# A change to a kernel

A Trainium2 kernel in raw Bass. Each change is traced through the code before it is run; then its result is given, and at the end why.

## The inputs

From the reference program:

~~~python
D_MODEL = 1024
BATCH = 1
SEQ = 128
DEPTH = 2
DEC_BATCH = 1
DEC_SEQ = 512
PAST_LEN = 128
GRID_W = 64
N_EVEN = (DEPTH + 1) // 2
N_ODD = DEPTH // 2
N_MOD = 6
RMS_EPS = 1e-6
ROPE_THETA = 10000.0
NEG_INF = -1e30
Q_BLOCK = 128
CONV_DIM = 512
CONV_W = 3
HEAD_DIM_B = 64
N_HEADS_B = 8
N_KV_B = 2
WINDOW = 128
BAND_BLOCK = 128
EVEN_IN = 3 * CONV_DIM + (N_HEADS_B + 2 * N_KV_B) * HEAD_DIM_B
EVEN_OUT = CONV_DIM + N_HEADS_B * HEAD_DIM_B
N_HEADS_C = 8
Q_LORA = 384
KV_LORA = 256
NOPE_C = 64
ROPE_C = 32
V_DIM_C = 64
MLA_SCALE = (NOPE_C + ROPE_C) ** -0.5
CHUNK = 128
N_GROUPS_D = 4
GROUP_DIM_D = 128
D_D = N_GROUPS_D * GROUP_DIM_D
ODD_IN = Q_LORA + KV_LORA + ROPE_C + 2 * D_D
ODD_OUT = N_HEADS_C * V_DIM_C + D_D
PEER_HEADS = 8
PEER_DK = 256
N_KEYS = 128
N_EXPERTS = N_KEYS * N_KEYS
PEER_TOPK = 16
PEER_BLOCK = 128
kernel_name = "hybrid_diffusion_prefix_step"
~~~

The reference program's inputs, by name, type and shape:

~~~text
x_prompt: float32 [1, 128, 1024]
x_sample: float32 [1, 512, 1024]
cache_attn_k: float32 [1, 1, 128, 2, 64]
cache_attn_v: float32 [1, 1, 128, 2, 64]
cache_mla_ckv: float32 [1, 1, 128, 256]
cache_mla_krope: float32 [1, 1, 128, 32]
c: float32 [1, 1024]
c_ctx: float32 [1024]
w_mod: float32 [2, 1024, 6144]
b_mod: float32 [2, 6144]
g_norm1: float32 [2, 1024]
g_norm2: float32 [2, 1024]
ev_w_in: float32 [1, 1024, 2304]
ev_conv_w: float32 [1, 3, 512]
ev_sink: float32 [1, 8]
ev_w_out: float32 [1, 1024, 1024]
od_w_in: float32 [1, 1024, 1696]
od_g_qnorm: float32 [1, 384]
od_w_uq: float32 [1, 384, 768]
od_g_kvnorm: float32 [1, 256]
od_w_ukv: float32 [1, 256, 1024]
od_g_sgu: float32 [1, 512]
od_w_spatial: float32 [1, 4, 128, 128]
od_b_spatial: float32 [1, 4, 128]
od_w_out: float32 [1, 1024, 1024]
peer_wq: float32 [2, 1024, 2048]
peer_subkeys: float32 [2, 8, 2, 128, 128]
peer_u: float32 [2, 16384, 1024]
peer_v: float32 [2, 16384, 1024]
g_final: float32 [1024]
~~~

## The kernel

This version passes the check below. Parts that the changes do not touch are left out, as marked.

~~~python
import concourse.bass as bass
from concourse import mybir
from contextlib import ExitStack
P = 128
D, KD = 1024, 8
NP_TOK, NL_TOK = 128, 512
T, NT = 640, 5
HALF = 320
NKEY, PICKS = 128, 128
NH = 8
EPS = 1e-6
SCALE_B, SCALE_C = 64.0 ** -0.5, 96.0 ** -0.5
SPLIT = 8
GROUP = 4
NEG = -1.0e30
def plan():
    chunks, products = [], []
    def add(layer, kind, n, made=1, size=1024, together=False):
        first = len(products)
# ... lines 20 to 39 left out
CHUNKS, PRODUCTS = plan()
# ... lines 41 to 44 left out
def build(nc, a):
    F, R, U32, BF = mybir.dt.float32, mybir.dt.float32r, mybir.dt.uint32, mybir.dt.bfloat16
    ALU, ACT, AX = mybir.AluOpType, mybir.ActivationFunctionType, mybir.AxisListType
    ctx = ExitStack()
    with ctx:
# ... lines 50 to 52 left out
        end = [base]
        def at(name, shape, off, dt=F):
            return nc.alloc_sbuf_tensor_at(name, shape, dt, offset=off)
        def sb(name, shape, dt=F):
            size = 4
            for n in shape[1:]:
                size *= n
            if dt == BF:
                size //= 2
            off = end[0]
            end[0] += (size + 31) // 32 * 32
            return at(name, shape, off, dt)
        def sem(name):
            return ctx.enter_context(nc.semaphore(name))
        x = sb("x", [P, KD, T])
        act_at = end[0]
        a_hi = sb("a_hi", [P, KD, T], R)
        a_lo = sb("a_lo", [P, KD, T], R)
        w_hi = sb("w_hi", [P, SPLIT, 1024], R)
        w_in = sb("w_in", [P, SPLIT, 1024])
        w_lo = at("w_lo", [P, SPLIT, 1024], end[0] - SPLIT * 4096, R)
        ident = sb("ident", [P, P])
        ones = sb("ones", [P, P])
        iota = sb("iota", [P, P])
# ... lines 77 to 82 stand in the diff
        g_norm = sb("g_norm", [P, 5, KD])
        gain = sb("gain", [P, 4, KD, 2])
        mod_v = sb("mod_v", [P, 3, 2])
        sink = sb("sink", [P, NH])
        conv_w = sb("conv_w", [P, 4, 3])
        g_small = sb("g_small", [P, 5])
# ... lines 89 to 94 stand in the diff
        picks = at("picks", [P, 3, NT, PICKS], tmp_at)
        a_out_at = end[0]
# ... lines 97 to 103 stand in the diff
        u_pad = at("u_pad", [P, 648], work + 26624)
        gate_c = at("gate_c", [P, T], work + 29216)
# ... lines 106 to 121 left out
        cq_lo = at("cq_lo", [P, 3, T], act_at + 7680, R)
        ckv_hi = at("ckv_hi", [P, 2, 768], act_at + 15360, R)
# ... lines 124 to 134 stand in the diff
        cand = at("cand", [P, NH, 16, 16], work + 40960)
        top_v = at("top_v", [P, 16, 16], work + 49152)
        top_i = at("top_i", [P, 16, 16], work + 50176, U32)
        top_f = at("top_f", [P, 16, 16], work + 51200)
        best = at("best", [P, NH, 16], work + 52224)
# ... lines 140 to 153 stand in the diff
        const1_in, cache_in, cache1_in = sem("const1_in"), sem("cache_in"), sem("cache1_in")
        raw_in = [sem(f"raw_in{i}") for i in range(SPLIT)]
        hi_done, lo_done, slot_ready = sem("hi_done"), sem("lo_done"), sem("slot_ready")
        made = sem("made")
        taken = [sem(f"taken{i}") for i in range(2)]
        mod_in = [sem(f"mod_in{i}") for i in range(8)]
        mod_b_in = [sem(f"mod_b_in{i}") for i in range(2)]
        x_in, ones_in, c_cols_in, c_ready = sem("x_in"), sem("ones_in"), sem("c_cols_in"), sem("c_ready")
        mod_pe_used = sem("mod_pe_used")
        mod_used, silu_ready = sem("mod_used"), sem("silu_ready")
        mod_v_in = [sem(f"mod_v_in{i}") for i in range(3)]
        mod_v_used, mod_v_sum, c_in = sem("mod_v_used"), sem("mod_v_sum"), sem("c_in")
# ... lines 166 to 172 left out
        pt_done, pt_ready, pv_done, pv_read = sem("pt_done"), sem("pt_ready"), sem("pv_done"), sem("pv_read")
        state_out = sem("state_out")
        mix_done, mix_read, vv_ready = sem("mix_done"), sem("mix_read"), sem("vv_ready")
        conv_ready, ss_ready, ss_inv, ss_root = sem("conv_ready"), sem("ss_ready"), sem("ss_inv"), sem("ss_root")
        lat_norm, lat_hi, lat_lo, kr_ready = sem("lat_norm"), sem("lat_hi"), sem("lat_lo"), sem("kr_ready")
        sc_done, sc_read = sem("sc_done"), sem("sc_read")
        subk_in = sem("subk_in")
        shifted, exp_done, picks_ready = sem("shifted"), sem("exp_done"), sem("picks_ready")
        turned, turned_read = sem("turned"), sem("turned_read")
        hot_ready, hot_used, gate_read = sem("hot_ready"), sem("hot_used"), sem("gate_read")
        gates_out = [sem(f"gates_out{i}") for i in range(2)]
# ... lines 184 to 198 stand in the diff
        WQ = {l: product_at(l, "wq") for l in range(2)}
        UM = {l: product_at(l, "u") for l in range(2)}
# ... lines 201 to 203 left out
        UC = {l: chunk_at(l, "u") for l in range(2)}
        VC = {l: chunk_at(l, "v") for l in range(2)}
        PIECES = 2
        A_EARLY = EARLY * SPLIT // 2
        A_LATE = (NKEY - EARLY * SPLIT) // 4
# ... lines 209 to 215 stand in the diff
        def local(b):
            lo, hi = max(1, b - 1), min(4, b + 1)
# ... lines 218 to 226 left out
        def wait(eng, s, value):
            if not isinstance(value, int) or value > 0:
                eng.wait_ge(s, value)
        def has_taken(eng, m):
            eng.wait_ge(taken[m % 2], m // 2 + 1)
# ... lines 232 to 239 stand in the diff
            layer, kind, i, size = CHUNKS[n][:4]
            if kind in ("u", "v"):
# ... lines 242 to 254 left out
        def _(sp):
# ... lines 256 to 269 left out
            for l in range(2):
# ... lines 271 to 281 left out
                with sp.Fori(0, BODIES) as i:
                    for u in range(SPLIT):
                        slot = (UC[l] + u) % SPLIT
                        sp.wait_ge(made, UM[l] - SPLIT + 1 + u + SPLIT * i)
                        sp.dma_start(landing(slot),
                                     a["u"][l, bass.ds(SPLIT * i + u, 1)].rearrange("o p n -> (o p) n"))\
                          .then_inc(raw_in[slot], 16)
                def load_values(c, u):
                    slot = (VC[l] + u) % SPLIT
                    sp.dma_start(landing(slot), a["v"][l, bass.ds(c, 1)].rearrange("o p n -> (o p) n"))\
                      .then_inc(raw_in[slot], 16)
                def load_ag(c, u):
# ... lines 294 to 308 stand in the diff
                    sp.wait_ge(*last_use(VC[l] + u - SPLIT))
                    load_values(u, u)
# ... lines 311 to 323 stand in the diff
                            sp.wait_ge(mod_v_used, u + 1 - 3 + 3 * i)
                            sp.dma_start(w_mod_v[:, u], a["w_mod"][1, bass.ds(u + 3 * i, 1)]
                                         .rearrange("o p n -> (o p) n")).then_inc(mod_v_in[u], 16)
            for k in range(KD):
                sp.wait_ge(y_ready, k + 1)
                sp.dma_start(a["y"][:, k, :], y[:, k, :]).then_inc(y_out, 16)
            sp.wait_ge(y_out, 16 * KD)
            sp.wait_ge(state_out, 16 * 4)
        @block.gpsimd
        def _(pool):
            def low(n, slot, size):
                pool.wait_ge(hi_done, n + 1)
                pool.tensor_tensor(w_lo[:, slot, 0:size], landing(slot, size),
                                   w_hi[:, slot, 0:size].bitcast(F), ALU.subtract).then_inc(lo_done, 1)
            def split_chunk(n):
                slot, size = n % SPLIT, CHUNKS[n][3]
                pool.wait_ge(raw_in[slot], 16 * (n // SPLIT + 1))
                pool.tensor_copy(w_hi[:, slot, 0:size], landing(slot, size)).then_inc(hi_done, 1)
                low(n, slot, size)
            def split_loop(first, start):
                with pool.Fori(start, BODIES) as i:
                    for u in range(SPLIT):
                        n = first + u
                        pool.wait_ge(raw_in[n % SPLIT], 16 * (n // SPLIT + 1) + 16 * i)
# ... lines 348 to 359 stand in the diff
                pe.wait_ge(lo_done, PRODUCTS[m][4] + 1)
                if m >= 2:
                    pe.wait_ge(taken[m % 2], m // 2)
                return acc[m % 2], PRODUCTS[m][4] % SPLIT
            def linear_step(out, w, width, k, kt, hi, lo, n, off=0):
                wh = w_hi[:, w, off + k * width:off + (k + 1) * width]
                wl = w_lo[:, w, off + k * width:off + (k + 1) * width]
# ... lines 367 to 369 left out
            def linear(out, w, width, kt, hi, lo, n, off=0):
                for k in range(kt):
                    mm = linear_step(out, w, width, k, kt, hi, lo, n, off)
                return mm
            def by_feature(m, width=P, kt=KD, hi=a_hi, lo=a_lo, cols=HALF, off=0):
                bank, w = begin(m)
# ... lines 376 to 406 left out
            def norm_sum(k, tiles=KD):
                i = norms[0]
                if k == 0 and i:
                    pe.wait_ge(var_ready, i)
                q = SQ[i] + k
                pe.wait_ge(sq_ready, q + 1)
                for h in range(2):
                    mm = pe.matmul(aux[0][:, h, 0:HALF], ones[:], tmp[:, q % 2, h * HALF:(h + 1) * HALF],
                                   start=(k == 0), stop=(k == tiles - 1), skip_group_check=True)
                mm.then_inc(sq_used, 1)
                if k == tiles - 1:
                    norms[0] += 1
# ... lines 419 to 516 left out
            def experts(l):
                def expert(m0, w, split_value, taken_value, beside=0, between=None):
# ... lines 519 to 521 left out
                    for h in range(2):
                        n = slice(h * HALF, (h + 1) * HALF)
                        for k in range(KD):
                            mm = linear_step(acc[m0 % 2][:, h, 0:HALF], w, P, k, KD, a_hi, a_lo, n)
                            if h == 1 and k == KD - 1:
                                mm.then_inc(made, 1)
                            if KD * h + k in spots:
                                between()
                with pe.Fori(0, EARLY) as i:
                    for u in range(SPLIT):
                        expert(UM[l] + u, (UC[l] + u) % SPLIT, UC[l] + u + 1 + SPLIT * i,
                               (UM[l] + u) // 2 + (SPLIT // 2) * i)
# ... lines 534 to 546 stand in the diff
                    for j in range(4):
                        tok = (4 * q + j) % 8
                        for part in range(3):
                            mm = pe.matmul(aux[(q % 4) // 2][:, q % 2, j * P:(j + 1) * P], one_a[:, tok, :],
                                           one_b[:, tok, part, :], start=(part == 0), stop=(part == 2))
                    mm.then_inc(hot_used, 1)
                def late(i):
                    for k in range(2):
# ... lines 555 to 603 stand in the diff
                         weights=lambda t, k: t[:, first:first + 4, k * P:(k + 1) * P])
            for m in range(IN[1], IN[1] + 10):
# ... lines 606 to 611 left out
            for t in range(NT):
# ... lines 613 to 615 left out
                for g in range(4):
                    out = aux[1][:, t % 2, g * P:(g + 1) * P]
                    pe.matmul(out, vv[:, t, g * P:(g + 1) * P], ws_t[:, g, :], start=True, stop=False)
                    mm = pe.matmul(out, ones[0:1, :], b_s[:, g, :], start=False, stop=True)
# ... lines 620 to 696 left out
        def _(act):
# ... lines 698 to 809 left out
                    take(m, halves(tmp[:, i % 2, :]), feature(m))
            def experts(l):
# ... lines 812 to 821 stand in the diff
                def early(i):
# ... lines 823 to 830 left out
                gate_in = picks[:, 2, :, :]
                act.activation(gate_in, gate_in, ACT.Exp).then_inc(exp_done, 1)
# ... lines 833 to 840 stand in the diff
                def store_gates(k, piece, first_token):
                    keys = slice(NKEY // PIECES * piece, NKEY // PIECES * (piece + 1))
                    act.dma_start(a["gate_s"][l, keys, :, bass.ds(first_token, 32)].rearrange("e p t -> p e t"),
                                  gates[k][:, keys, :]).then_inc(gates_out[k], 16)
                def late(i):
                    for k in range(2):
                        q = 0
                        for u in range(SPLIT):
                            c = SPLIT * (EARLY + k) + BRIDGE + u
                            m0 = UM[l] + c
# ... lines 851 to 894 stand in the diff
            root()
# ... lines 896 to 986 left out
        def _(dve):
# ... lines 988 to 993 left out
            def step(ins):
                note(ins)
                settle()
# ... lines 997 to 1015 left out
            def add_to_x(k, l, row, banks, free):
                parts = [(slice(0, P), banks[0][:, 0:P], 0), (slice(P, HALF), banks[0][:, P:HALF], 1),
                         (slice(HALF, T), banks[1][:, 0:HALF], 1)]
                for i, (cols, src, c) in enumerate(parts):
                    ins = dve.scalar_tensor_tensor(x[:, k, cols], src, mod[:, l, KD * row + k, c:c + 1],
# ... lines 1021 to 1053 left out
            def gains(n):
                row = (1, 4)[n % 2]
                step(dve.scalar_tensor_tensor(gain[:, n], mod[:, n // 2, KD * row:KD * row + KD, :], 1.0,
                                              g_norm[:, n, :].unsqueeze(2).to_broadcast([P, KD, 2]),
# ... lines 1058 to 1063 stand in the diff
            dve.wait_ge(lo_ready, KD)
            tile = FIRST_MOD
# ... lines 1066 to 1099 left out
            for u in range(NUNIT + 3):
# ... lines 1101 to 1110 left out
                if u < NUNIT:
# ... lines 1112 to 1117 left out
                    if b > 0:
                        note(ins)
                        skip = P * (local(b)[0] - b)
                        ins = dve.scalar_tensor_tensor(s_sb[:, u % 4, P:n], s_bank(u)[:, P:n], SCALE_B,
# ... lines 1122 to 1145 left out
            def top16(heads, values, indices, data):
                for half in range(2):
# ... lines 1148 to 1153 left out
                    settle()
                    if half == 0:
# ... lines 1156 to 1161 stand in the diff
                    top16(16, top_v, top_i, lambda h: scores[:, t, h, :])
                    step(dve.tensor_copy(top_f[:], top_i[:]))
                    side = [v[:].rearrange("p (h s) k -> p h s k", s=2) for v in (top_v, top_f)]
# ... lines 1165 to 1177 left out
                    gate = picks[:, 2, t, :].rearrange("p (h k) -> p h k", h=NH)
                    ins = dve.tensor_tensor(gate, best[:], best[:, :, 0:1].to_broadcast([P, NH, 16]),
# ... lines 1180 to 1183 left out
                dve.wait_ge(exp_done, l + 1)
                every = picks[:, 2, :, :].rearrange("p t (h k) -> p (t h) k", h=NH)
# ... lines 1186 to 1207 stand in the diff
                                one_b[:, tok % 8], iota_b[:].unsqueeze(1).to_broadcast([P, 3, NKEY]),
                                picks_t[:, 1, column], picks_t[:, 2:5, column].to_broadcast([P, 3, NKEY]),
# ... lines 1210 to 1218 stand in the diff
                    dve.tensor_tensor(p_raw[:, k % 2, :], ag[:, k % 4, 0, :], ag[:, k % 4, 1, :], ALU.mult)\
                       .then_inc(p_made, 1)
# ... lines 1221 to 1232 stand in the diff
                                                 op0=ALU.mult, op1=ALU.add, accum_out=mod_v[:, s, c:c + 1])\
                           .then_inc(mod_v_sum, 1)
# ... lines 1235 to 1273 stand in the diff
            route(0)
            experts(0)
# ... lines 1276 to 1279 left out
            dve.wait_ge(ss_ready, NT)
            step(dve.tensor_scalar(ss[:, 0:NT], ss[:, 0:NT], 1.0 / 512, EPS, ALU.mult, ALU.add))
            dve.reciprocal(ss[:, 0:NT], ss[:, 0:NT]).then_inc(ss_inv, 1)
# ... lines 1283 to 1295 left out
            for n in range(NT):
# ... lines 1297 to 1305 left out
                for src, cols in parts:
                    ins = dve.tensor_tensor(lo[:, k, cols], src, hi[:, k, cols].bitcast(F), ALU.subtract)
# ... lines 1308 to 1349 left out
           "iota": np.tile(np.arange(NKEY, dtype=f), (P, 1))}
# ... lines 1351 to 1376 left out
    def chunks(w, n=None):
# ... lines 1378 to 1441 left out
        args[name] = nc.dram_tensor(name, (2, NKEY, P, T), f32, kind="Internal").ap()
# ... lines 1443 to 1450 left out
~~~

## The check

Each version is built for the chip and then run in the instruction-level simulator with its race detector on. The run must end, and the outputs must be finite and agree with the reference within bounds. A version can fail by a data race, a semaphore race, a deadlock, NaN or inf, wrong values, a read of memory that it has not written, or a refusal by the build. The simulator fills memory that was never written with NaN and refuses most reads of bytes that still belong to an earlier tile.

## Change 1, to the kernel above

~~~diff
--- before.py
+++ after.py
@@ -77,6 +77,7 @@
         iota_b = sb("iota_b", [P, P], BF)
         mask = sb("mask", [P, 384])
         perm = sb("perm", [P, P])
+        rope_at = end[0]
         rope = sb("rope", [P, 2, NL_TOK])
         mod = sb("mod", [P, 2, 48, 2])
         b_mod = sb("b_mod", [P, 2, 48])
@@ -89,6 +90,7 @@
         stat = sb("stat", [P, 4, 8])
         ss = sb("ss", [P, 8])
         c_cols = sb("c_cols", [P, KD, 2])
+        tok = sb("tok", [P, 1])
         tmp_at = end[0]
         tmp = sb("tmp", [P, 2, T])
         rstd = sb("rstd", [P, T])
@@ -97,7 +99,7 @@
         a_out = sb("a_out", [P, 2, T])
         work = end[0]
         room = base + slab_bytes - work
-        assert room >= 54304, room
+        assert room >= 62464, room
         y = at("y", [P, KD, T], work)
         kT = at("kT", [P, 768], work + 20480)
         vt = at("vt", [P, 6, P], work + 23552)
@@ -124,11 +126,10 @@
         ckv_lo = at("ckv_lo", [P, 2, 768], act_at + 21504, R)
         k_head = at("k_head", [96, 2, 768], act_at + 27648)
         q_head = at("q_head", [96, 2, T], act_at + 33792)
-        c_all = at("c_all", [P, 2, D], work + 36416)
+        c_all = at("c_all", [P, 2, D], work + 54272)
         w_mod = at("w_mod", [P, 8, D], work)
         w_mod_b = at("w_mod_b", [P, 2, D], work + 44608)
-        c_all_v = at("c_all_v", [P, 2, D], work + 37888)
-        w_mod_v = at("w_mod_v", [P, 3, D], work + 25600)
+        w_mod_v = at("w_mod_v", [P, 3, D], work + 40960)
         unread = at("unread", [P, D], a_out_at)
         scores = at("scores", [P, NT, 16, NKEY], work)
         subk = at("subk", [P, 16, NKEY], work + 40960)
@@ -140,14 +141,23 @@
         place = at("place", [P, NH, 16], work + 52736, U32)
         part_i = at("part_i", [P, NH, 16], work + 53248, U32)
         part_f = at("part_f", [P, NH, 16], work + 53760)
-        g_sum = at("g_sum", [P, NH], work + 54272)
         gates = [at(f"gates{i}", [P, NKEY, 32], work + 16384 * i) for i in range(2)]
         one_a = at("one_a", [P, 8, NKEY], work + 32768, BF)
         one_b = at("one_b", [P, 8, 3, NKEY], work + 34816, BF)
         picks_t = at("picks_t", [P, 5, T], work + 40960)
         part_b = at("part_b", [P, T], work + 32768, BF)
-        ag = at("ag", [P, 4, 2, T], work)
-        p_raw = at("p_raw", [P, 2, T], work + 20480)
+        ag = at("ag", [P, 4, 2, NL_TOK], work)
+        p_raw = at("p_raw", [P, 2, NL_TOK], work + 16384)
+        p_his = at("p_his", [P, SPLIT, NL_TOK], act_at, R)
+        p_los = at("p_los", [P, SPLIT, NL_TOK], act_at + 16384, R)
+        found = at("found", [P, 4, D], work + 20480)
+        total = at("total", [P, D], work + 36864)
+        where = at("where", [P, 2, PICKS], rope_at)
+        where_now = at("where_now", [P, 2, 8], rope_at + 1024, U32)
+        act_now = at("act_now", [P, 8], rope_at + 1088)
+        part_now = at("part_now", [P, 8], rope_at + 1120)
+        act_p = [nc.dram_tensor(f"act_p{l}", (NKEY * P * NP_TOK, 1), F, kind="Internal").ap() for l in range(2)]
+        act_p_rows = [t.rearrange("(c p t) o -> c p (t o)", c=NKEY, p=P) for t in act_p]
         acc = [ctx.enter_context(nc.psum_tensor(f"acc{i}", [P, 2, 512], F)) for i in range(2)]
         aux = [ctx.enter_context(nc.psum_tensor(f"aux{i}", [P, 2, 512], F)) for i in range(2)]
         const_in = sem("const_in")
@@ -184,15 +194,19 @@
         a_st = [sem(f"a_stored{i}") for i in range(4)]
         ag_in = [sem(f"ag_in{i}") for i in range(4)]
         p_made, p_hi, p_lo = sem("p_made"), sem("p_hi"), sem("p_lo")
-        v_done, v_taken = sem("v_done"), sem("v_taken")
+        v_done, v_taken, v_sum = sem("v_done"), sem("v_taken"), sem("v_sum")
+        hi_v, where_ready = sem("hi_v"), sem("where_ready")
+        found_in = [sem(f"found_in{i}") for i in range(4)]
+        act_in = [sem(f"act_in{i}") for i in range(2)]
+        part_ready, added, total_turned = sem("part_ready"), sem("added"), sem("total_turned")
         y_ready, y_out = sem("y_ready"), sem("y_out")
         block = ctx.enter_context(nc.Block())
         N_CONST, N_CONST1 = 10, 5
         BY_DVE = 10
         FIRST_MOD = 16
-        MOD_BESIDE = {1: 2, **{n: 3 for n in range(8, 12)}, **{n: 2 for n in range(12, 21)}}
+        MOD_BESIDE = {1: 2, **{n: 3 for n in range(6, 10)}, **{n: 2 for n in range(10, 19)}}
         MOD_BEFORE_ROPE, MOD_BEFORE_CONV = 14, (6, 4, 4, 4)
-        EARLY = 5
+        EARLY = 7
         BRIDGE = 1
         BUILT = 2
         OUT = {l: product_at(l, "out") for l in range(2)}
@@ -209,7 +223,11 @@
         A_ALL = (A_EARLY + A_LATE, A_EARLY + A_LATE, A_LATE, A_LATE)
         BODIES = NKEY // SPLIT
         NUNIT = NT * NH
-        FIRST_G = {0: 0, 1: NKEY // GROUP}
+        QUADS = PICKS // 4
+        GROUPS = NL_TOK // GROUP
+        V_BANKS = [(b, h) for b in ("aux1", "aux0", "acc0", "acc1") for h in range(2)]
+        ADDS = [("latent", k) for k in range(4)] + [("prompt", k) for k in range(4)] + \
+               [(side, k) for k in range(4, KD) for side in ("latent", "prompt")]
         SQ = [0, 8, 16, 24, 27, 29, 37]
         MIXED_AT = [3, 5, 7, 9] + [2 * NT * (j + 1) + 4 for j in range(3)]
         UNITS0 = [(j, s, b) for j in range(4) for s in range(2) for b in range(NT)]
@@ -232,8 +250,11 @@
         def last_use(n):
             layer, kind, i, size, first, past = CHUNKS[n]
             if kind == "v":
-                return v_done, 16 * (FIRST_G[layer] + i // GROUP + 1)
+                return v_done, NKEY * layer + i + 1
             return made, past
+        def v_bank(dt):
+            name, h = V_BANKS[dt]
+            return {"aux1": aux[1], "aux0": aux[0], "acc0": acc[0], "acc1": acc[1]}[name][:, h, :]
         def landing(slot, size=1024):
             return w_in[:, slot, 0:size]
         def source(n):
@@ -294,15 +315,15 @@
                     if not (isinstance(c, int) and c < 4):
                         sp.wait_ge(p_made, NKEY * l + c - 3)
                     for w, src in enumerate((a["act_s"], a["gate_s"])):
-                        sp.dma_start(ag[:, u % 4, w], src[l, bass.ds(c, 1)].rearrange("o p n -> (o p) n"))\
+                        sp.dma_start(ag[:, u % 4, w], src[l, bass.ds(c, 1), :, P:T].rearrange("o p n -> (o p) n"))\
                           .then_inc(ag_in[u % 4], 16)
                 for u in range(GROUP):
                     sp.wait_ge(*last_use(VC[l] + u - SPLIT))
                     load_values(u, u)
                 for k in range(2):
-                    sp.wait_ge(gates_out[k], 16 * PIECES * 2 * NT * (l + 1))
+                    sp.wait_ge(gates_out[k], 16 * PIECES * 2 * (NT - 1) * (l + 1))
                 for s in range(2):
-                    sp.wait_ge(a_st[s], 16 * (A_ALL[s] * l + SPLIT // 2))
+                    sp.wait_ge(a_st[s], 32 * (A_ALL[s] * l + SPLIT // 2))
                 for u in range(GROUP):
                     load_ag(u, u)
                 for u in range(GROUP, SPLIT):
@@ -311,13 +332,13 @@
                 for u in range(GROUP, SPLIT):
                     load_ag(u, u)
                 for s in range(4):
-                    sp.wait_ge(a_st[s], 16 * A_ALL[s] * (l + 1))
+                    sp.wait_ge(a_st[s], 32 * A_ALL[s] * (l + 1))
                 if l == 0:
                     for u in range(3):
                         sp.dma_start(w_mod_v[:, u], a["w_mod"][1, u]).then_inc(mod_v_in[u], 16)
                 with sp.Fori(1, BODIES) as i:
                     for u in range(SPLIT):
-                        sp.wait_ge(v_done, 16 * (FIRST_G[l] + u // GROUP - 1) + 32 * i)
+                        sp.wait_ge(v_done, NKEY * l - SPLIT + u + 1 + SPLIT * i)
                         load_values(u + SPLIT * i, u)
                         load_ag(u + SPLIT * i, u)
                         if l == 0 and u < 3:
@@ -348,12 +369,45 @@
                         pool.sem_inc(slot_ready, 1)
                         pool.tensor_copy(w_hi[:, n % SPLIT, :], landing(n % SPLIT)).then_inc(hi_done, 1)
                         low(n + SPLIT * i, n % SPLIT, 1024)
+            rows_of_v = a["v"].rearrange("l c p n -> (l c p) n")
+            def fetch(l, i, u):
+                half, k = u // 4, PICKS * l + u + SPLIT * i
+                if u % 4 == 0:
+                    pool.wait_ge(where_ready, QUADS * l + half + 1 + 2 * i)
+                if not (isinstance(i, int) and l == 0 and u < 4):
+                    pool.wait_ge(added, k - 3)
+                pool.sem_inc(slot_ready, 1)
+                pool.indirect_dma_start(found[:, u % 4, :], None, rows_of_v,
+                                        bass.IndirectOffsetOnAxis(ap=where_now[:, 0, u:u + 1], axis=0))\
+                    .then_inc(found_in[u % 4], 16)
+                if u % 4 == 0 and not (isinstance(i, int) and l == 0):
+                    pool.wait_ge(part_ready, QUADS * l + half - 1 + 2 * i)
+                    pool.sem_inc(slot_ready, 1)
+                pool.indirect_dma_start(act_now[:, u:u + 1], None, act_p[l],
+                                        bass.IndirectOffsetOnAxis(ap=where_now[:, 1, u:u + 1], axis=0))\
+                    .then_inc(act_in[half], 16)
+            def values_loop(l):
+                def body(i):
+                    for u in range(SPLIT):
+                        slot, n = (VC[l] + u) % SPLIT, NKEY * l + u + SPLIT * i
+                        pool.wait_ge(hi_v, n + 1)
+                        pool.tensor_tensor(w_lo[:, slot, :], landing(slot), w_hi[:, slot, :].bitcast(F),
+                                           ALU.subtract).then_inc(lo_done, 1)
+                        if isinstance(i, int) and u == 0:
+                            for s in range(4):
+                                pool.wait_ge(a_st[s], 32 * A_ALL[s] * (l + 1))
+                        fetch(l, i, u)
+                body(0)
+                with pool.Fori(1, BODIES) as i:
+                    body(i)
             for l in range(2):
                 for n in range(len(CHUNKS)):
                     if CHUNKS[n][0] == l and CHUNKS[n][1] not in ("u", "v"):
                         split_chunk(n)
                 split_loop(UC[l], 0)
-                split_loop(VC[l], 0)
+                for k in range(2):
+                    pool.wait_ge(gates_out[k], 16 * PIECES * 2 * (NT - 1) * (l + 1))
+                values_loop(l)
         @block.tensor
         def _(pe):
             def begin(m):
@@ -534,13 +588,13 @@
                 for c in range(SPLIT * EARLY, SPLIT * EARLY + BRIDGE):
                     expert(UM[l] + c, (UC[l] + c) % SPLIT, UC[l] + c + 1, (UM[l] + c) // 2)
                 pe.wait_ge(picks_ready, l + 1)
-                for n in range(15 * l, 15 * l + 15):
-                    t, w = (n - 15 * l) // 3, n % 3
+                for n in range(12 * l, 12 * l + 12):
+                    t, w = 1 + (n - 12 * l) // 3, n % 3
                     if n >= 4:
                         pe.wait_ge(turned_read, n - 3)
                     pe.transpose(aux[(n % 4) // 2][:, n % 2, 0:P], picks[:, w, t, :], ident[:])\
                       .then_inc(turned, 1)
-                pe.wait_ge(turned_read, 15 * (l + 1))
+                pe.wait_ge(turned_read, 12 * (l + 1))
                 def gates_of_four(n, q):
                     wait(pe, gate_read, n - 3)
                     pe.wait_ge(hot_ready, n + 1)
@@ -555,49 +609,64 @@
                         built = iter(range(16))
                         def next_four():
                             q = next(built)
-                            gates_of_four(160 * l + 16 * k + q + 32 * i, q)
+                            gates_of_four(GROUPS * l + 16 * k + q + 32 * i, q)
                         for u in range(SPLIT):
                             c = SPLIT * (EARLY + k) + BRIDGE + u
                             expert(UM[l] + c, (UC[l] + c) % SPLIT, UC[l] + c + 1 + 2 * SPLIT * i,
                                    (UM[l] + c) // 2 + SPLIT * i, BUILT, next_four)
                 late(0)
-                with pe.Fori(1, NT) as i:
+                with pe.Fori(1, NT - 1) as i:
                     late(i)
                 for c in range(NKEY - SPLIT + BRIDGE, NKEY):
                     expert(UM[l] + c, (UC[l] + c) % SPLIT, UC[l] + c + 1, (UM[l] + c) // 2)
-                for m in (UM[l] + NKEY - 2, UM[l] + NKEY - 1):
-                    has_taken(pe, m)
-                def values(i, first=False, last=False):
-                    for gg in range(2):
-                        g = FIRST_G[l] + 2 * i + gg
-                        if not (first and gg == 0):
-                            pe.wait_ge(p_lo, 4 * g + 4)
-                        pe.wait_ge(lo_done, VC[l] + 4 * (2 * i + gg) + 4)
-                        for o in range(16):
-                            dt, h = o // 2, o % 2
-                            wait(pe, v_taken, 16 * g + o - 3)
-                            out = acc[(o % 4) // 2][:, o % 2, 0:HALF]
-                            n = slice(h * HALF, (h + 1) * HALF)
-                            for c in range(GROUP):
-                                if first and gg == 0 and o == 0:
-                                    pe.wait_ge(p_lo, 4 * g + c + 1)
-                                w = (VC[l] + GROUP * gg + c) % SPLIT
-                                ps = GROUP * gg + c
-                                wh, wl = w_hi[:, w, dt * P:(dt + 1) * P], w_lo[:, w, dt * P:(dt + 1) * P]
-                                pe.matmul(out, wh, a_hi[:, ps, n], start=(c == 0), stop=False)
-                                pe.matmul(out, wh, a_lo[:, ps, n], start=False, stop=False)
-                                mm = pe.matmul(out, wl, a_hi[:, ps, n], start=False, stop=(c == GROUP - 1))
-                            mm.then_inc(v_done, 1)
-                            if last and gg == 1 and o >= 3 and o % 2 == 1:
-                                norm_sum((o - 3) // 2)
+                def value_step(dt, u, start, stop):
+                    w = (VC[l] + u) % SPLIT
+                    wh, wl = w_hi[:, w, dt * P:(dt + 1) * P], w_lo[:, w, dt * P:(dt + 1) * P]
+                    pe.matmul(v_bank(dt), wh, p_his[:, u, :], start=start, stop=False)
+                    pe.matmul(v_bank(dt), wh, p_los[:, u, :], start=False, stop=False)
+                    return pe.matmul(v_bank(dt), wl, p_his[:, u, :], start=False, stop=stop)
+                def chunk_ready(i, u):
+                    pe.wait_ge(p_lo, NKEY * l + u + 1 + SPLIT * i)
+                    pe.wait_ge(lo_done, VC[l] + u + 1 + SPLIT * i)
+                def values(i, first=False, past=SPLIT):
+                    for u in range(past):
+                        chunk_ready(i, u)
+                        for dt in range(KD):
+                            if first and u == 0 and dt == 0:
+                                pe.wait_ge(gate_read, GROUPS * (l + 1))
+                            if first and u == 0 and dt == 4:
+                                for m in (UM[l] + NKEY - 2, UM[l] + NKEY - 1):
+                                    has_taken(pe, m)
+                            mm = value_step(dt, u, first and u == 0, False)
+                        mm.then_inc(v_done, 1)
                 values(0, first=True)
                 with pe.Fori(1, BODIES - 1) as i:
                     values(i)
-                values(BODIES - 1, last=True)
-                norm_sum(KD - 1)
+                values(BODIES - 1, past=GROUP)
+                for u in range(GROUP, SPLIT):
+                    chunk_ready(BODIES - 1, u)
+                for dt in range(KD):
+                    for u in range(GROUP, SPLIT):
+                        mm = value_step(dt, u, False, u == SPLIT - 1)
+                        if dt == KD - 1:
+                            mm.then_inc(v_done, 1)
+                    if dt < KD - 1:
+                        mm.then_inc(v_sum, 1)
+                    if dt == 3:
+                        pe.wait_ge(added, PICKS * (l + 1))
+                        pe.wait_ge(v_taken, 16 * l + 2)
+                        for k in range(KD):
+                            mm = pe.transpose(v_bank(k // 4)[:, k % 4 * P:(k % 4 + 1) * P],
+                                              total[:, k * P:(k + 1) * P], ident[:])
+                        mm.then_inc(total_turned, 1)
+                    if dt in (5, 6):
+                        norm_sum(2 * dt - 10)
+                        norm_sum(2 * dt - 9)
+                for k in range(4, KD):
+                    norm_sum(k)
             out_and_route(0)
             experts(0)
-            pe.wait_ge(v_taken, 16 * FIRST_G[1])
+            pe.wait_ge(v_taken, 16)
             first = chunk_at(1, "dzv") % SPLIT
             for i, tiles in enumerate(((0, 1), (2, 3), (4,))):
                 by_token(DZV + i, tiles, 512, ready=3 * KD if i == 0 else None,
@@ -812,10 +881,12 @@
                 def activation(slot, m0, made_value, stores, taken_value, c):
                     out = a_out[:, slot, :] if slot < 2 else tmp[:, slot - 2, :]
                     act.wait_ge(made, made_value)
-                    wait(act, a_st[slot], 16 * stores)
+                    wait(act, a_st[slot], 32 * stores)
                     act.activation(halves(out), feature(m0), ACT.Gelu_apprx_tanh).then_inc(taken[m0 % 2], 1)
                     act.wait_ge(taken[m0 % 2], taken_value)
-                    act.dma_start(a["act_s"][l, bass.ds(c, 1)].rearrange("o p n -> (o p) n"), out)\
+                    act.dma_start(a["act_s"][l, bass.ds(c, 1), :, P:T].rearrange("o p n -> (o p) n"), out[:, P:T])\
+                       .then_inc(a_st[slot], 16)
+                    act.dma_start(act_p_rows[l][bass.ds(c, 1)].rearrange("o p n -> (o p) n"), out[:, 0:P])\
                        .then_inc(a_st[slot], 16)
                 def late_stores(c):
                     return A_ALL[c % 4] * l + (A_EARLY if c % 4 < 2 else 0) + (c - EARLY * SPLIT) // 4
@@ -833,8 +904,8 @@
                 for c in range(SPLIT * EARLY, SPLIT * EARLY + BRIDGE):
                     m0 = UM[l] + c
                     activation(c % 4, m0, m0 + 1, late_stores(c), m0 // 2 + 1, c)
-                for n in range(15 * l, 15 * l + 15):
-                    t, w = (n - 15 * l) // 3, n % 3
+                for n in range(12 * l, 12 * l + 12):
+                    t, w = 1 + (n - 12 * l) // 3, n % 3
                     act.wait_ge(turned, n + 1)
                     act.activation(picks_t[:, w, t * P:(t + 1) * P], aux[(n % 4) // 2][:, n % 2, 0:P],
                                    ACT.Copy).then_inc(turned_read, 1)
@@ -851,44 +922,54 @@
                             activation(c % 4, m0, m0 + 1 + 16 * i, late_stores(c) + 4 * i,
                                        m0 // 2 + 1 + 8 * i, c + 16 * i)
                             for _ in range(BUILT):
-                                n = 160 * l + 16 * k + q + 32 * i
+                                n = GROUPS * l + 16 * k + q + 32 * i
                                 act.wait_ge(hot_used, n + 1)
                                 half, qq = q // 8, q % 8
                                 if qq == 0:
-                                    wait(act, gates_out[half], 16 * PIECES * (2 * NT * l + k + 2 * i))
+                                    wait(act, gates_out[half], 16 * PIECES * (2 * (NT - 1) * l + k + 2 * i))
                                 act.activation(gates[half][:, :, 4 * qq:4 * qq + 4].rearrange("p e t -> p t e"),
                                                aux[(q % 4) // 2][:, q % 2, :].rearrange("p (t e) -> p t e", t=4),
                                                ACT.Copy).then_inc(gate_read, 1)
                                 q += 1
                                 if q % 8 == 0:
-                                    act.wait_ge(gate_read, 160 * l + 16 * k + q + 32 * i)
+                                    act.wait_ge(gate_read, GROUPS * l + 16 * k + q + 32 * i)
                                     for piece in range(PIECES):
-                                        store_gates(half, piece, 128 * i + 64 * k + 32 * half)
+                                        store_gates(half, piece, P + 128 * i + 64 * k + 32 * half)
                 late(0)
-                with act.Fori(1, NT) as i:
+                with act.Fori(1, NT - 1) as i:
                     late(i)
+                def high_v(i, u):
+                    slot = (VC[l] + u) % SPLIT
+                    act.wait_ge(raw_in[slot], 16 * ((VC[l] + u) // SPLIT + 1) + 16 * i)
+                    act.activation(w_hi[:, slot, :], landing(slot), ACT.Copy).then_inc(hi_v, 1)
+                def high_p(i, u):
+                    n = NKEY * l + u + SPLIT * i
+                    act.wait_ge(p_made, n + 1)
+                    if isinstance(i, int) and i == 0:
+                        act.wait_ge(made, UM[l] + NKEY)
+                    else:
+                        act.wait_ge(v_done, n - SPLIT + 1)
+                    act.activation(p_his[:, u, :], p_raw[:, u % 2, :], ACT.Copy).then_inc(p_hi, 1)
                 for c in range(NKEY - SPLIT + BRIDGE, NKEY):
                     m0 = UM[l] + c
+                    if c == NKEY - 1:
+                        high_p(0, 0)
                     activation(c % 4, m0, m0 + 1, late_stores(c), m0 // 2 + 1, c)
-                def high_p(i, chunks=range(SPLIT)):
-                    for k in chunks:
-                        n = NKEY * l + k + SPLIT * i
-                        act.wait_ge(p_made, n + 1)
-                        if not (isinstance(i, int) and i == 0):
-                            act.wait_ge(v_done, 16 * (FIRST_G[l] + k // GROUP - 1) + 32 * i)
-                        act.activation(a_hi[:, k, :], p_raw[:, k % 2, :], ACT.Copy).then_inc(p_hi, 1)
-                high_p(0, range(GROUP))
-                if l == 0:
-                    act.dma_start(c_all_v[:], a["c_all"]).then_inc(c_in, 16)
-                    act.wait_ge(c_in, 32)
-                    act.activation(c_all_v[:], c_all_v[:], ACT.Silu).then_inc(silu_ready, 1)
-                high_p(0, range(GROUP, SPLIT))
+                    if c >= NKEY - 6:
+                        high_v(0, c - NKEY + 6)
+                high_p(0, 1)
+                for u in range(2, SPLIT):
+                    if u >= 6:
+                        high_v(0, u)
+                    high_p(0, u)
                 with act.Fori(1, BODIES) as i:
-                    high_p(i)
+                    for u in range(SPLIT):
+                        high_v(i, u)
+                        high_p(i, u)
             out_and_route(0)
             experts(0)
             def x_complete(l):
-                return lambda k: act.wait_ge(v_taken, 16 * (FIRST_G[l] + NKEY // GROUP) - 14 + 2 * k)
+                return lambda k: act.wait_ge(v_taken, 16 * l + ADDS.index(("prompt", k)) + 1)
             squares(x, complete=x_complete(0))
             for dst, name in ((perm, "perm1"), (rope, "rope1"), (ws_t, "ws_t"), (b_s, "b_s"), (g_sgu, "g_sgu")):
                 act.dma_start(dst[:], a[name]).then_inc(const1_in, 16)
@@ -1058,6 +1139,8 @@
                                               ALU.add, ALU.mult))
             gains(0)
             step(dve.tensor_copy(iota_b[:], iota[:]))
+            step(dve.tensor_tensor_reduce(out=unread[:, 0:P], in0=ident[:], in1=iota[:], scale=1.0, scalar=0.0,
+                                          op0=ALU.mult, op1=ALU.add, accum_out=tok[:]))
             variance()
             normed(0)
             step(dve.memset(u_pad[:], 0.0))
@@ -1156,6 +1239,9 @@
                         for h in range(heads):
                             note(dve.match_replace(data(h), values[:, h, r], data(h), NEG))
                         settle()
+            def next_where(half, first):
+                dve.tensor_copy(where_now[:, :, 4 * half:4 * half + 4], where[:, :, bass.ds(first, 4)])\
+                   .then_inc(where_ready, 1)
             def route(l):
                 four = [P, NH, 16, 16]
                 for t in range(NT):
@@ -1186,22 +1272,30 @@
                 sums = cand[:].rearrange("p h i j -> p (h i j)")[:, 0:NT * NH]
                 step(dve.tensor_reduce(sums, every, AX.X, ALU.add))
                 step(dve.reciprocal(sums, sums))
+                step(dve.scalar_tensor_tensor(where[:, 0, :], picks[:, 1, 0, :], float(P), picks[:, 0, 0, :],
+                                              ALU.mult, ALU.add))
+                step(dve.tensor_scalar(where[:, 1, :], where[:, 0, :], float(NP_TOK), tok[:, 0:1],
+                                       ALU.mult, ALU.add))
                 dve.tensor_tensor(every, every, sums.unsqueeze(2).to_broadcast([P, NT * NH, 16]), ALU.mult)\
                    .then_inc(picks_ready, 1)
-                dve.wait_ge(turned_read, 15 * (l + 1))
+                if l:
+                    step(dve.tensor_scalar(where[:, 0, :], where[:, 0, :], float(NKEY * P), None, ALU.add))
+                for half in range(2):
+                    next_where(half, 4 * half)
+                dve.wait_ge(turned_read, 12 * (l + 1))
                 for part in range(2):
-                    step(dve.tensor_copy(part_b[:], picks_t[:, 2 + part, :]))
-                    step(dve.tensor_tensor(picks_t[:, 3 + part, :], picks_t[:, 2 + part, :], part_b[:],
-                                           ALU.subtract))
-                    step(dve.tensor_copy(picks_t[:, 2 + part, :], part_b[:]))
+                    gate, rest = picks_t[:, 2 + part, P:T], picks_t[:, 3 + part, P:T]
+                    step(dve.tensor_copy(part_b[:, P:T], gate))
+                    step(dve.tensor_tensor(rest, gate, part_b[:, P:T], ALU.subtract))
+                    step(dve.tensor_copy(gate, part_b[:, P:T]))
             def experts(l):
                 def one_hots(i):
                     for q in range(32):
-                        n = 160 * l + q + 32 * i
+                        n = GROUPS * l + q + 32 * i
                         wait(dve, hot_used, n - 1)
                         for j in range(4):
                             tok = 4 * q + j
-                            column = bass.ds(P * i + tok, 1)
+                            column = bass.ds(P + P * i + tok, 1)
                             dve.tensor_scalar(one_a[:, tok % 8, :], iota_b[:], picks_t[:, 0, column], None,
                                               ALU.is_equal)
                             ins = dve.scalar_tensor_tensor(
@@ -1210,9 +1304,9 @@
                                 ALU.is_equal, ALU.mult)
                         ins.then_inc(hot_ready, 1)
                 one_hots(0)
-                with dve.Fori(1, NT) as i:
+                with dve.Fori(1, NT - 1) as i:
                     one_hots(i)
-                def form(i, k, first=False):
+                def form(i, k):
                     n = NKEY * l + k + SPLIT * i
                     dve.wait_ge(ag_in[k % 4], 32 * (32 * l + k // 4 + 1) + 64 * i)
                     wait(dve, p_lo, n - 1)
@@ -1221,12 +1315,11 @@
                 def low_p(i, k):
                     n = NKEY * l + k + SPLIT * i
                     dve.wait_ge(p_hi, n + 1)
-                    dve.tensor_tensor(a_lo[:, k, :], p_raw[:, k % 2, :], a_hi[:, k, :].bitcast(F), ALU.subtract)\
+                    dve.tensor_tensor(p_los[:, k, :], p_raw[:, k % 2, :], p_his[:, k, :].bitcast(F), ALU.subtract)\
                        .then_inc(p_lo, 1)
                 def modulate_v(i, s):
                     dve.wait_ge(mod_v_in[s], 16 + 16 * i)
-                    w, c_v = w_mod_v[:, s, :], c_all_v
-                    dve.wait_ge(silu_ready, 2)
+                    w, c_v = w_mod_v[:, s, :], c_all
                     for c in range(2):
                         wait(dve, mod_v_sum, 2 * s + c + 6 * i)
                         dve.tensor_tensor_reduce(out=unread[:], in0=w, in1=c_v[:, c, :], scale=1.0, scalar=0.0,
@@ -1235,39 +1328,65 @@
                     dve.wait_ge(mod_v_sum, 2 * s + 2 + 6 * i)
                     dve.tensor_copy(mod[:, 1, bass.ds(3 * i + s, 1), :], mod_v[:, s:s + 1, :])\
                        .then_inc(mod_v_used, 1)
-                def sums(i, last=False):
-                    for gg in range(2):
-                        g = FIRST_G[l] + gg + 2 * i
-                        for o in range(16):
-                            if l == 0 and (gg, o) in ((0, 7), (0, 15), (1, 7)):
-                                modulate_v(i, {(0, 7): 0, (0, 15): 1, (1, 7): 2}[gg, o])
-                            if not (last and gg == 1):
-                                j, later = o // 4, (i if gg == 0 else i + 1)
-                                k = j + (GROUP if gg == 0 else 0)
-                                if o % 4 == 0:
-                                    form(later, k)
-                                if o % 4 == 2:
-                                    low_p(later, k)
-                            dt, h = o // 2, o % 2
-                            bank = acc[(o % 4) // 2][:, o % 2, :]
-                            dve.wait_ge(v_done, o + 1 + 16 * g)
-                            wait(dve, v_taken, 16 * g - 16 + o + 1)
-                            if h == 0:
-                                dve.scalar_tensor_tensor(x[:, dt, 0:P], bank[:, 0:P], mod[:, l, 40 + dt, 0:1],
-                                                         x[:, dt, 0:P], ALU.mult, ALU.add)
-                                cols, src = slice(P, HALF), bank[:, P:HALF]
-                            else:
-                                cols, src = slice(HALF, T), bank[:, 0:HALF]
-                            dve.scalar_tensor_tensor(x[:, dt, cols], src, mod[:, l, 40 + dt, 1:2], x[:, dt, cols],
-                                                     ALU.mult, ALU.add).then_inc(v_taken, 1)
-                for k in range(GROUP):
-                    form(0, k)
-                    low_p(0, k)
-                sums(0)
+                def parts(q, half):
+                    dve.wait_ge(act_in[half], 64 * (QUADS // 2 * l + 1) + 64 * q)
+                    cols = slice(4 * half, 4 * half + 4)
+                    dve.tensor_tensor(part_now[:, cols], act_now[:, cols],
+                                      picks[:, 2, 0, bass.ds(8 * q + 4 * half, 4)], ALU.mult)\
+                       .then_inc(part_ready, 1)
+                    dve.wait_ge(part_ready, QUADS * l + half + 1 + 2 * q)
+                def add_row(q, half, j, first=False):
+                    k = PICKS * l + 4 * half + j + SPLIT * q
+                    u = 4 * half + j
+                    dve.wait_ge(found_in[j], 16 * (QUADS * l + half + 1) + 32 * q)
+                    wait(dve, added, k)
+                    if first:
+                        dve.tensor_scalar(total[:], found[:, j, :], part_now[:, u:u + 1], None, ALU.mult)\
+                           .then_inc(added, 1)
+                    else:
+                        dve.scalar_tensor_tensor(total[:], found[:, j, :], part_now[:, u:u + 1], total[:],
+                                                 ALU.mult, ALU.add).then_inc(added, 1)
+                def chunk(i, u, q=None, half=0, first=False):
+                    form(i, u)
+                    if l == 0 and u in (3, 5, 7):
+                        modulate_v(i, (3, 5, 7).index(u))
+                    if q is not None:
+                        if u % 4 == 0:
+                            parts(q, half)
+                        add_row(q, half, u % 4, first and u % 4 == 0)
+                    low_p(i, u)
+                def body(i, last=False):
+                    for u in range(SPLIT):
+                        half = (u // 4 + 1) % 2
+                        chunk(i, u, i - 1 if half else i, half)
+                        if u % 4 == 3 and not (last and u == 7):
+                            dve.wait_ge(added, PICKS * l + u - 3 + SPLIT * i)
+                            next_where(half, 4 + u - 3 + 8 * i if half else 8 + 8 * i)
+                for u in range(4):
+                    chunk(0, u)
+                for u in range(4, SPLIT):
+                    chunk(0, u, 0, 0, first=True)
+                dve.wait_ge(added, PICKS * l + 4)
+                next_where(0, 8)
                 with dve.Fori(1, BODIES - 1) as i:
-                    sums(i)
-                sums(BODIES - 1, last=True)
-                dve.wait_ge(v_taken, 16 * (FIRST_G[l] + 32))
+                    body(i)
+                body(BODIES - 1, last=True)
+                parts(BODIES - 1, 1)
+                for j in range(4):
+                    add_row(BODIES - 1, 1, j)
+                for n, (side, k) in enumerate(ADDS):
+                    if side == "latent":
+                        if k < KD - 1:
+                            dve.wait_ge(v_sum, (KD - 1) * l + k + 1)
+                        else:
+                            dve.wait_ge(v_done, NKEY * (l + 1))
+                        cols, src, c = slice(P, T), v_bank(k), 1
+                    else:
+                        dve.wait_ge(total_turned, l + 1)
+                        cols, src, c = slice(0, P), v_bank(k // 4)[:, k % 4 * P:(k % 4 + 1) * P], 0
+                    dve.scalar_tensor_tensor(x[:, k, cols], src, mod[:, l, 40 + k, c:c + 1], x[:, k, cols],
+                                             ALU.mult, ALU.add).then_inc(v_taken, 1)
+                dve.wait_ge(v_taken, 16 * (l + 1))
                 if l == 0:
                     dve.wait_ge(mod_v_used, 48)
             out_and_route(0)
~~~

### Trace

1. The diff, hunk by hunk:
   - `rope_at` and `tok` are added; the room assert rises to 62464.
   - `c_all` moves to work+54272, `c_all_v` goes, and `w_mod_v` moves to work+40960.
   - `g_sum` goes. `ag` and `p_raw` shrink to 512 columns. `p_his`, `p_los`, `found`, `total`, `where`, `where_now`, `act_now`, `part_now` and DRAM `act_p` are added.
   - Semaphores `v_sum`, `hi_v`, `where_ready`, `found_in`, `act_in`, `part_ready`, `added` and `total_turned` are added. `MOD_BESIDE` changes and `EARLY` becomes 7.
   - `GROUPS`, `V_BANKS` and `ADDS` replace `FIRST_G`; `last_use` for v counts one per chunk.
   - SP: `ag` loads only latent columns; `a_st` counts 32 per store.
   - Pool: `fetch` and `values_loop` replace `split_loop(VC[l], 0)`.
   - PE: 12 transposes, 4 late bodies, values accumulated over all chunks in 8 banks, and transposes of `total`.
   - ACT: two stores per activation, `high_v`, `high_p`.
   - DVE: `tok`, `where`, `parts`, `add_row`, final adds.

2. Space. Up to `work`: x, a_hi, a_lo 61440; w_hi, w_in 65536; ident, ones, iota 1536; iota_b 256; mask 1536; perm 512; rope 4096; mod 768; b_mod 384; g_norm 160; gain 256; mod_v, sink, conv_w, g_small 160; stat, ss, c_cols, tok 256; tmp and rstd 7680; a_out 5120. The sum is 149696, and with 62464 it is 212160. The Trainium skill gives about 208 KiB usable, 212992 bytes. `slab_bytes` is in left-out lines, but 832 bytes remain under that figure.

3. Expert counts with `EARLY = 7`. Early covers c 0..55 (28 per slot 0 and 1), the bridge 56, late 57..120 over four bodies, the tail 121..127. `A_LATE` is 72/4 = 18, so `A_ALL` is (46, 46, 18, 18). Two stores of 16 match `32 * stores`. The counts agree.

4. Are the gathered rows the right ones? The dense path gives `gates[a, b]` with a from `picks[0]` and b from `picks[1]`, stored with b as the chunk. `where[:, 0]` is `picks[1] * 128 + picks[0]`, matching `(l c p)`. `where[:, 1]` is that times 128 plus `tok`, where `tok` is the sum of ident times iota, the partition number. The largest value is below 2^21, exact in fp32. The layer offset 16384 is added after `where[:, 1]` is formed. The indices hold.

5. Can `where_now` be overwritten under a gather? Body i, u = 3 waits `added` at 128l+8i, so picks 8i-4..8i-1 are consumed, then writes half 1 from column 8i+4. Body 15 writes from 124, the last quad. `where_ready` receives 2 + 1 + 15 + 14 = 32 per layer, matching `QUADS`. `parts` has also waited for `act_in`, so both kinds of gather have landed. It closes.

6. `act_in[half]` is shared by four DMAs. The wait for quad 2q+half is 64 × (16l + 1 + q), the full count. The next quad of that half waits `part_ready` at 32l + half - 1 + 2i, which follows that wait. No increments of two generations mix. `found_in[u % 4]` is held by `added >= k - 3`, so one row is in flight per buffer.

7. Overlays. `found` (20480..36864) covers gates1 and part of the one-hots; Pool waits for every `gates_out`, which follows `gate_read`, `hot_used` and `hot_ready`. `p_raw` follows `ag_in`, issued after the same waits on SP. `p_his` lies over `a_hi` and `a_lo`, and `high_p(0, u)` waits `made` at UM+128. `where` over `rope` is read until the last quad; the rope reload stands behind `v_taken` 16 on ACT. These close for the printed lines.

8. PSUM. Values at dt 0..3 use aux after `gate_read` 128(l+1); dt 4..7 use acc after the last two `taken`. `total` goes to both aux1 banks after `v_taken` 16l+2, the takes of latents 0 and 1. `norm_sum` uses aux0, and its squares need the prompt adds, later than latents 2 and 3. No conflict appears.

9. Start of the values in layer 0: can it stall? ACT at c = 122 runs `high_v(0, 0)`, whose load needs U chunk 120 made, already so. At c = 126 `high_v(0, 4)` needs chunk 124 made and the gate stores finished, also so. `high_p(0, 0)` needs `p_made` 1, which DVE gives after `form(0, 0)`. Pool waits `hi_v` n+1 per chunk, and `lo_done` still rises once per v chunk. Layer 0 can proceed.

10. What went with `split_loop(VC[l], 0)`? That loop ran `pool.tensor_copy(w_hi[...]).then_inc(hi_done, 1)` for each v chunk. Now the high part is made by ACT: `act.activation(w_hi[:, slot, :], landing(slot), ACT.Copy).then_inc(hi_v, 1)`. Does anything still count v chunks in `hi_done`? `low` is unchanged: `pool.wait_ge(hi_done, n + 1)`, with n the index in `CHUNKS` over everything.

11. Numbers. Let V = `VC[0]`. After layer 0's other chunks and its U loop, `hi_done` is V. Layer 0's `values_loop` adds nothing to `hi_done`. Layer 1 starts with `split_chunk(n)`, whose first n is V+128. It raises `hi_done` to V+1, then `low` waits for V+129.

12. Could layer 1's plain chunks instead have small indices, with `plan` left out? In the earlier version Pool alone raises `hi_done` in the printed lines, in the order layer 0 plain, U, V, then layer 1. With layer 1's chunks numbered ahead of layer 0's U, layer 0's U waits would exceed the count and the earlier version would have stopped. So the v chunks of layer 0 precede them.

13. Can another increment fill the gap of 128? The printed increments of `hi_done` are in `split_chunk` and `split_loop`, both behind the same Pool queue, which is stopped in `low`. The passing version needed exactly one per chunk from them. PE then waits at `begin` for `lo_done` of layer 1's first product, and ACT and DVE wait for PE.

14. Forecast. The riskiest data accesses (`found`, `where_now`, the shared `act_in`) close by the waits named. The missing `hi_done` increments stop Pool on every schedule at the first chunk of layer 1, with layer 0 running through. The likely end is a hang.

Verdict before the run: it deadlocks (chance of passing: 4 in 100).

### Result

The version deadlocked.

~~~text
DeadlockException: Deadlock detected!
simulate(): machine quiescent with 22 timeline(s) still parked — deadlock:
  core 0 I-1520: parked on SemWait { wait: SyncWait { sync_type: semaphore, id: 112, ant_name: Some("hi_done"), wait_mode: sem_ge_imm, wait_value: Some(299), wait_reg: None }, receive_overhead_ns: 35 }
  core 0 I-18142: parked on SemWait { wait: SyncWait { sync_type: semaphore, id: 115, ant_name: Some("made"), wait_mode: sem_ge_imm, wait_value: Some(171), wait_reg: None }, receive_overhead_ns: 8 }
[cut]
~~~

## Trying a fix

Step 11 found the fault: the wait on `hi_done` for 299 is its V+129, so V is 170 and layer 0's 128 v chunks are missing. Restoring one `hi_done` increment per v chunk in `values_loop` keeps every `CHUNKS` index valid. The cut message also shows `made` waiting for 171.

~~~diff
--- before.py
+++ after.py
@@ -392,4 +392,5 @@
                         slot, n = (VC[l] + u) % SPLIT, NKEY * l + u + SPLIT * i
                         pool.wait_ge(hi_v, n + 1)
+                        pool.sem_inc(hi_done, 1)
                         pool.tensor_tensor(w_lo[:, slot, :], landing(slot), w_hi[:, slot, :].bitcast(F),
                                            ALU.subtract).then_inc(lo_done, 1)
~~~

Pool adds one to `hi_done` after each `hi_v` wait, so the count is 298 when layer 1 begins and its first copy makes it 299. All increments stay on Pool, behind its earlier waits, so no semaphore race should come from them. No memory is added. The remaining risk is a fault that shows only in layer 1, or in left-out lines; the printed layer 1 counts for `added`, `part_ready`, `v_done` and `a_st` agree. Chance of passing: 73 in 100.

The patched version passed the check.

The pass confirms that the missing `hi_done` increments were the fault, and that layer 1 holds under the check; the patched version was not run on a chip. It is a cure: each added increment follows `pool.wait_ge(hi_v, n + 1)`, so it stands for a finished high part. It gives up no part of the change and adds one Pool instruction per v chunk. The wait value in `low` is another place to mend.

## Why change 1 failed

The wait `pool.wait_ge(hi_done, n + 1)` takes its value from an index over all of `CHUNKS`, so it needs one increment for every chunk up to and including its own, whichever engine makes the high part. The rule comes from the code's arithmetic. Before the change `split_loop(VC[l], 0)` supplied the increments of the v chunks and kept the two in step. A chip would hang on the unpatched version too (not run), since the only printed instructions that could still raise the semaphore stand behind this wait on Pool.

The trace in hindsight. Steps 10 and 11 decided it, and both hold. One detail of step 7 is false: `p_his` (16384 bytes from `act_at`) lies inside `a_hi` (20480 bytes) alone, and it is `p_los`, from `act_at + 16384`, that lies over the end of `a_hi` and part of `a_lo`. The wait on `made` still covers both, since `low_p` waits for `p_hi`. In the same step `found` does not cover all of `gates1`: that buffer starts at work+16384, and its first 4096 bytes lie under `p_raw`, which the step's waits on SP cover. Recounted: 149696 and 212160 bytes in step 2, (46, 46, 18, 18) in step 3, and 2 + 1 + 15 + 14 = 32 in step 5.

Step 12 inferred the chunk order from the earlier version because `plan` is left out; the message fits it, and the passing patch bears it out. Step 7 rested partly on left-out lines for the `rope` reload. The result settles step 9's doubt, since layer 0 ran through Pool's loop. The patched version leaves the accesses of steps 5 to 8 as they were, and it passed.

To carry over. When a change moves part of a loop's work to another engine and counts it in a new semaphore, check every remaining wait on the old semaphore whose value still counts that part's increments, as a value from a global index does, also in the next layer.
